# HGRN2 head outputs: transposes moved to a PSUM bank of their own and deferred to the next pair's forget-gate slot

A Trainium2 kernel in raw Bass, reviewed for correctness before it was run.

## The reference

~~~python
import jax, jax.numpy as jnp
from jax import lax
import numpy as np
D_MODEL = 2048
BATCH = 1
SEQ = 256
DEPTH = 1
CHUNK = 64
EPS = 1e-6
ATTN_HEADS = 16
ATTN_KV_HEADS = 2
ATTN_HEAD_DIM = 64
ATTN_GROUP = ATTN_HEADS // ATTN_KV_HEADS
ATTN_WIDTH = ATTN_HEADS * ATTN_HEAD_DIM
ATTN_KV_WIDTH = ATTN_KV_HEADS * ATTN_HEAD_DIM
WINDOW = 128
WINDOW_CHUNKS = WINDOW // CHUNK
HG_WIDTH = D_MODEL - ATTN_WIDTH
HG_EXPAND = 128
HG_HEADS = HG_WIDTH // HG_EXPAND
HG_KEY_DIM = HG_EXPAND
HG_VAL_DIM = HG_WIDTH // HG_HEADS
HG_KEY_WIDTH = HG_HEADS * HG_KEY_DIM
D_MIX = ATTN_WIDTH + HG_WIDTH
D_FF = 5632
CONV_WIDTH = 3
SPLIT_SIZES = (ATTN_WIDTH, ATTN_KV_WIDTH, ATTN_KV_WIDTH, HG_KEY_WIDTH, HG_KEY_WIDTH, HG_WIDTH, HG_WIDTH)
SPLIT_POINTS = tuple(int(s) for s in np.cumsum(SPLIT_SIZES)[:-1])
D_IN_PROJ = int(sum(SPLIT_SIZES))
kernel_name = "hybrid_swa_hgrn2_convffn"
def rms_norm(x, gain):
    xf = x.astype(jnp.float32)
    y = xf * lax.rsqrt(jnp.mean(xf * xf, axis=-1, keepdims=True) + EPS)
    return (y * gain.astype(jnp.float32)).astype(x.dtype)
def alibi_slopes(n_heads):
    return jnp.asarray(np.array([2.0 ** (-8.0 * (h + 1) / n_heads) for h in range(n_heads)], dtype=np.float32))
def sliding_window_attention(q, k, v, q_gain, k_gain, sinks):
    B, S = q.shape[0], q.shape[1]
    nc = S // CHUNK
    qc = rms_norm(q.reshape(B, nc, CHUNK, ATTN_KV_HEADS, ATTN_GROUP, ATTN_HEAD_DIM), q_gain)
    kc = rms_norm(k.reshape(B, nc, CHUNK, ATTN_KV_HEADS, ATTN_HEAD_DIM), k_gain)
    vc = v.reshape(B, nc, CHUNK, ATTN_KV_HEADS, ATTN_HEAD_DIM)
    def band(t):
        tp = jnp.pad(t, ((0, 0), (WINDOW_CHUNKS - 1, 0), (0, 0), (0, 0), (0, 0)))
        return jnp.concatenate([tp[:, j:j + nc] for j in range(WINDOW_CHUNKS)], axis=2)
    kb, vb = band(kc), band(vc)
    scores = jnp.einsum('bnqhgd,bnkhd->bnhgqk', qc, kb).astype(jnp.float32) * (ATTN_HEAD_DIM ** -0.5)
    chunk_idx = jnp.arange(nc)
    q_pos = chunk_idx[:, None] * CHUNK + jnp.arange(CHUNK)[None, :]
    k_pos = (chunk_idx[:, None] - (WINDOW_CHUNKS - 1)) * CHUNK + jnp.arange(WINDOW)[None, :]
    dist = jnp.abs(q_pos[:, :, None] - k_pos[:, None, :]).astype(jnp.float32)
    valid = k_pos >= 0
    slopes = alibi_slopes(ATTN_HEADS).reshape(ATTN_KV_HEADS, ATTN_GROUP)
    scores = scores - slopes[None, None, :, :, None, None] * dist[None, :, None, None, :, :]
    scores = jnp.where(valid[None, :, None, None, None, :], scores, -1e30)
    sink = jnp.broadcast_to(sinks.astype(jnp.float32).reshape(1, 1, ATTN_KV_HEADS, ATTN_GROUP, 1, 1),
                            scores.shape[:-1] + (1,))
    probs = jax.nn.softmax(jnp.concatenate([scores, sink], axis=-1), axis=-1)[..., :-1]
    out = jnp.einsum('bnhgqk,bnkhd->bnqhgd', probs.astype(vb.dtype), vb)
    return out.reshape(B, S, ATTN_WIDTH)
def hgrn2(q, f, i, g, lower_bound, norm_gain):
    B, S = q.shape[0], q.shape[1]
    nc = S // CHUNK
    out_dtype = q.dtype
    qf = jax.nn.silu(q.astype(jnp.float32))
    forget = lower_bound + (1.0 - lower_bound) * jax.nn.sigmoid(f.astype(jnp.float32))
    kf = 1.0 - forget
    log_f = jnp.log(forget)
    def to_chunks(t, d):
        return t.reshape(B, nc, CHUNK, HG_HEADS, d).transpose(1, 0, 3, 2, 4)
    xs = (to_chunks(qf, HG_KEY_DIM), to_chunks(kf, HG_KEY_DIM),
          to_chunks(log_f, HG_KEY_DIM), to_chunks(i.astype(jnp.float32), HG_VAL_DIM))
    causal = jnp.tril(jnp.ones((CHUNK, CHUNK), dtype=bool))
    def step(state, inp):
        q_c, k_c, lf_c, v_c = inp
        b = jnp.cumsum(lf_c, axis=-2)
        rel = b[..., :, None, :] - b[..., None, :, :]
        decay = jnp.exp(jnp.where(causal[:, :, None], rel, -jnp.inf))
        scores = jnp.einsum('bhtd,bhsd,bhtsd->bhts', q_c, k_c, decay)
        intra = jnp.einsum('bhts,bhsv->bhtv', scores, v_c)
        inter = jnp.einsum('bhtd,bhdv->bhtv', q_c * jnp.exp(b), state)
        b_last = b[..., -1:, :]
        new_state = (jnp.exp(b_last)[..., 0, :, None] * state
                     + jnp.einsum('bhsd,bhsv->bhdv', k_c * jnp.exp(b_last - b), v_c))
        return new_state, intra + inter
    state0 = jnp.zeros((B, HG_HEADS, HG_KEY_DIM, HG_VAL_DIM), jnp.float32)
    _, ys = lax.scan(step, state0, xs)
    o = ys.transpose(1, 0, 3, 2, 4).reshape(B, S, HG_HEADS, HG_VAL_DIM)
    o = rms_norm(o, norm_gain)
    o = o * jax.nn.silu(g.astype(jnp.float32)).reshape(B, S, HG_HEADS, HG_VAL_DIM)
    return o.reshape(B, S, HG_WIDTH).astype(out_dtype)
def conv_ffn(h, w_up, conv_w, conv_b, w_down):
    S = h.shape[1]
    u = h @ w_up
    up = jnp.pad(u, ((0, 0), (CONV_WIDTH - 1, 0), (0, 0)))
    u = sum(conv_w[j] * up[:, j:j + S] for j in range(CONV_WIDTH)) + conv_b
    a, b = jnp.split(u, 2, axis=-1)
    return (jax.nn.silu(a) * b) @ w_down
def setup_inputs(seed: int = 0) -> dict:
    key = jax.random.key(seed)
    ks = jax.random.split(key, 16)
    nrm = jax.random.normal
    return {
        "x": nrm(ks[0], (BATCH, SEQ, D_MODEL), jnp.float32),
        "attn_norm": 1.0 + 0.02 * nrm(ks[1], (DEPTH, D_MODEL), jnp.float32),
        "w_in": nrm(ks[2], (DEPTH, D_MODEL, D_IN_PROJ), jnp.float32) * D_MODEL ** -0.5,
        "q_norm": 1.0 + 0.02 * nrm(ks[3], (DEPTH, ATTN_HEAD_DIM), jnp.float32),
        "k_norm": 1.0 + 0.02 * nrm(ks[4], (DEPTH, ATTN_HEAD_DIM), jnp.float32),
        "attn_sinks": 0.5 * nrm(ks[5], (DEPTH, ATTN_HEADS), jnp.float32),
        "hg_lb_logits": 0.5 * nrm(ks[6], (DEPTH + 1, HG_KEY_WIDTH), jnp.float32),
        "hg_norm": 1.0 + 0.02 * nrm(ks[7], (DEPTH, HG_VAL_DIM), jnp.float32),
        "w_out": nrm(ks[8], (DEPTH, D_MIX, D_MODEL), jnp.float32) * D_MIX ** -0.5,
        "ffn_norm": 1.0 + 0.02 * nrm(ks[9], (DEPTH, D_MODEL), jnp.float32),
        "w_ffn_up": nrm(ks[10], (DEPTH, D_MODEL, 2 * D_FF), jnp.float32) * D_MODEL ** -0.5,
        "ffn_conv_w": nrm(ks[11], (DEPTH, CONV_WIDTH, 2 * D_FF), jnp.float32) * CONV_WIDTH ** -0.5,
        "ffn_conv_b": 0.01 * nrm(ks[12], (DEPTH, 2 * D_FF), jnp.float32),
        "w_ffn_down": nrm(ks[13], (DEPTH, D_FF, D_MODEL), jnp.float32) * D_FF ** -0.5,
    }
def reference(x, attn_norm, w_in, q_norm, k_norm, attn_sinks, hg_lb_logits, hg_norm, w_out,
              ffn_norm, w_ffn_up, ffn_conv_w, ffn_conv_b, w_ffn_down):
    lower_bounds = jnp.cumsum(jax.nn.softmax(hg_lb_logits.astype(jnp.float32), axis=0), axis=0)
    for l in range(DEPTH):
        h = rms_norm(x, attn_norm[l])
        p = h @ w_in[l]
        aq, ak, av, hq, hf, hi, hg = jnp.split(p, SPLIT_POINTS, axis=-1)
        attn_out = sliding_window_attention(aq, ak, av, q_norm[l], k_norm[l], attn_sinks[l])
        hg_out = hgrn2(hq, hf, hi, hg, lower_bounds[l], hg_norm[l])
        mix = jnp.concatenate([attn_out, hg_out], axis=-1)
        x = x + mix @ w_out[l]
        h = rms_norm(x, ffn_norm[l])
        x = x + conv_ffn(h, w_ffn_up[l], ffn_conv_w[l], ffn_conv_b[l], w_ffn_down[l])
    return x
_drawn_inputs = setup_inputs
def setup_inputs(seed=0):
    import zlib
    import numpy as np
    out = dict(_drawn_inputs(seed))
    spreads = {}
    factors = {'attn_norm': 3.967,
     'q_norm': 8.0,
     'k_norm': 8.0,
     'attn_sinks': 8.0,
     'hg_norm': 6.236,
     'ffn_norm': 11.593,
     'ffn_conv_b': 24.499}
    for name, (base, spread) in spreads.items():
        noise = np.random.default_rng([zlib.crc32(name.encode()), seed]).standard_normal(out[name].shape)
        drawn = base * np.exp(spread * noise) if base else spread * noise
        out[name] = __import__('jax').numpy.asarray(drawn.astype(out[name].dtype))
    for name, factor in factors.items():
        out[name] = (out[name] * factor).astype(out[name].dtype)
    return out
~~~

## The kernel before

This version passed the check below.

Parts that the change does not touch are left out, as marked.

~~~python
import concourse.bass as bass
from concourse import mybir
from contextlib import ExitStack
F32 = mybir.dt.float32
F32R = mybir.dt.float32r
I32 = mybir.dt.int32
ACT = mybir.ActivationFunctionType
ALU = mybir.AluOpType
AX = mybir.AxisListType.X
P = 128
D_MODEL, SEQ, CHUNK = 2048, 256, 64
EPS = 1e-6
HEADS, KV_HEADS, HEAD_DIM = 16, 2, 64
HG_HEADS, HG_DIM = 8, 128
D_FF, CONV = 5632, 3
KT = D_MODEL // P
KT_FF = D_FF // P
TT = SEQ // P
RING = 4
HALF_UNIT = 512
FREE = 1
BANK_PAIRS = 2
GC = 256
GT = 512
Q_GROUPS = HEADS * HEAD_DIM // GC
PAIRS = HG_HEADS // 2
COL_Q, COL_KV = 0, HEADS * HEAD_DIM
COL_HQ = COL_KV + 2 * KV_HEADS * HEAD_DIM
COL_HF = COL_HQ + HG_HEADS * HG_DIM
COL_HI = COL_HF + HG_HEADS * HG_DIM
COL_HG = COL_HI + HG_HEADS * HG_DIM
BLOCK = 4
LEVELS = [4, 8, 16, 32, 64]
MASKED_LEVELS = LEVELS[:-1]
NARROW = 32
NL = len(LEVELS)
HALF = P // 2
UP_GROUPS = D_FF // GC
OUT_GROUPS = D_MODEL // GT
COLUMN_TILES = [slice(0, HALF), slice(HALF, P)]
NARROW_TILES = [slice(k, k + NARROW) for k in range(0, P, NARROW)]
CHUNKS = KT // 4
Q_F0 = 1 + Q_GROUPS
QUADS_OUT = KT // 8
Q_OUT = Q_F0 + 4 * PAIRS
Q_UP = Q_OUT + QUADS_OUT * OUT_GROUPS
Q_DOWN = Q_UP + 2 * UP_GROUPS
DOWN_UNITS = KT_FF // 2
G_OUT = 0
G_UP = G_OUT + OUT_GROUPS
G_DOWN = G_UP + 2 * UP_GROUPS
KEYS = 2 * P
PENALTIES = 12
FAR = -1e34
ROW = P * 4
EXP_MAX = 2.0 ** 62
FORGET_MIN = 2.0 ** -63
def hybrid_layer(nc, x, attn_norm, w_in, q_norm, k_norm, sinks, lb_logits, hg_norm, w_out,
                 ffn_norm, w_up, conv_w, conv_b, w_down, out):
    ctx = ExitStack()
    with ctx:
        def sb(name, shape, dt=F32):
            return ctx.enter_context(nc.sbuf_tensor(name, shape, dt))
        def sem(name):
            return ctx.enter_context(nc.semaphore(name))
# ... lines 66 to 82 left out
        N_SMALL = 2 * HG_HEADS + 3 + 2 * KT
        N_CONV = 2 * D_FF // P
# ... lines 85 to 96 left out
        X_GAIN = [0, KT]
        LB = 2 * KT
        Q_GAIN = LB + 2 * HG_HEADS
        K_GAIN = Q_GAIN + 1
        HG_GAIN = Q_GAIN + 2
        C_BIAS = N_SMALL
# ... lines 103 to 124 left out
        U = sb_at(place, "U", [P, 2, SEQ + 2])
        C = sb_at(place, "C", [P, 2, 2, SEQ])
# ... lines 127 to 129 left out
        FE = sb_at(place, "FE", [P, 2, SEQ])
        setup_place = list(place)
        QE = sb_at(place, "QE", [P, 2, SEQ])
        GE = sb_at(place, "GE", [P, TT, GC])
        OG = sb_at(place, "OG", [P, TT, 2, P])
        V = sb_at(place, "V", [P, TT, 2 * P])
        SG = sb_at(place, "SG", [P, 2 * SEQ])
        SQ = sb_at(place, "SQ", [P, 2 * SEQ])
        RS = sb_at(place, "RS", [P, 2 * SEQ])
        ST = sb_at(place, "ST", [P, 2, 3, P])
        shared = list(place)
        K = sb_at(place, "K", [P, 2, SEQ])
        LF = sb_at(place, "LF", [P, 2 * SEQ])
        B = sb_at(place, "B", [P, 2 * SEQ])
        XK = sb_at(place, "XK", [P, NL, 2 * SEQ])
        QB = sb_at(place, "QB", [P, 2 * SEQ])
        KB = sb_at(place, "KB", [P, 2 * SEQ])
        twice_centre = sb_at(place, "twice_centre", [P, 2 * SEQ // BLOCK])
        ahead_of_e = list(place)
        E = sb_at(place, "E", [P, NL + 1, 2, 2 * SEQ // 2])
# ... lines 150 to 155 left out
        QN = sb_at(place, "QN", [P, 2, SEQ])
        PR = sb_at(place, "PR", [P, 4, KEYS])
        top = sb_at(place, "top", [P, 4, TT])
        place = list(setup_place)
        PT = sb_at(place, "PT", [P, 2, 2, 2, 2, P])
# ... lines 161 to 167 left out
        bank = [ctx.enter_context(nc.psum_tensor(f"bank{i}", [P, 512], F32)) for i in range(8)]
# ... lines 169 to 213 left out
        o_made, o_squared, o_ln, o_rs = sem("o_made"), sem("o_squared"), sem("o_ln"), sem("o_rs")
        o_gated, o_turned, hg_hi, hg_lo = sem("o_gated"), sem("o_turned"), sem("hg_hi"), sem("hg_lo")
        u_cleared, tap2, tap1, tap0 = sem("u_cleared"), sem("tap2"), sem("tap1"), sem("tap0")
        silu_a, ab_made, gated_hi, gated_lo = (
# ... lines 218 to 223 left out
        w_out_v = w_out.rearrange("(k p) n -> p k n", p=P)
        w_up_v = w_up.rearrange("(k p) n -> p k n", p=P)
        w_down_v = w_down.rearrange("(k p) n -> p k n", p=P)
        x_v = x.rearrange("(t p) n -> p t n", p=P)
        out_v = out.rearrange("(t p) n -> p t n", p=P)
        def pair_of(group):
            b = 2 * ((group + 1) % BANK_PAIRS)
            return bank[b], bank[b + 1]
        bank_x = [bank[4], bank[5], bank[6], bank[7], bank[1], bank[2], bank[3], bank[4]]
        X_BANKS = 7
        bank_rows = bank[5]
        bank_s, bank_p = bank[2:4], bank[4:6]
        low_banks, high_banks = [bank[0], bank[6]], [bank[1], bank[7]]
        banks_att = [high_banks if quad % 2 else low_banks for quad in range(Q_F0 + 1)]
        banks_o_att = [banks_att[3][0], banks_att[4][0], bank_s[0], bank_s[1]]
        bank_k_mean = bank[6]
        head_means = [banks_att[g + 1][1][:, 0:8].rearrange("p (a t b) -> p a t b", a=2, t=TT)
                      for g in range(Q_GROUPS)]
        banks_f = [None] + [low_banks if j % 2 else high_banks for j in range(1, PAIRS)]
        banks_q = [high_banks if j % 2 else low_banks for j in range(PAIRS)]
        bank_ig = [high_banks] + banks_f[1:]
        bank_scores = [bank[2:4], bank[4:6]]
        bank_o = bank[4]
        IG_QUADS = [Q_F0 + 4 * j + c for j in range(PAIRS) for c in (2, 3)]
        OF_I, OF_G = slice(0, GC), slice(GC, 2 * GC)
        CROSS, WITHIN = slice(P, 2 * P), 2 * P
        def loads_until(quad):
            if isinstance(quad, int):
                return quad + 1 + sum(q <= quad for q in IG_QUADS)
            return quad + 1 + len(IG_QUADS)
        def level_columns(l):
            return l // 4, (l % 4) * P
        def halves(ap, width):
            v = ap.rearrange("p (n two w) -> p n two w", two=2, w=width)
            return v[:, :, 0, :], v[:, :, 1, :]
        block = ctx.enter_context(nc.Block())
        @block.sync
        def _(sp):
            def load_unit(quad, i, view, row, rows_n, col, cols_n):
                sp.wait_ge(units_split, quad * RING + i + 1)
                sp.dma_start(raw[:, i, :].rearrange("p (k n) -> p k n", k=rows_n),
                             view[:, row:row + rows_n, bass.ds(col, cols_n)]).then_inc(loaded[i], 16)
            def load_channels(quad, view, col):
                for i in range(RING):
                    load_unit(quad, i, view, 4 * i, 4, col, GC)
# ... lines 269 to 295 left out
            load_channels(Q_F0 + 1, w_in_v, COL_HQ)
            with sp.Fori(0, PAIRS - 1) as j:
                load_i_and_g(j * 4 + Q_F0 + 2, j)
                load_channels(j * 4 + Q_F0 + 4, w_in_v, j * GC + COL_HF + GC)
                load_channels(j * 4 + Q_F0 + 5, w_in_v, j * GC + COL_HQ + GC)
            load_i_and_g(Q_OUT - 2, PAIRS - 1)
            with sp.Fori(0, OUT_GROUPS) as n:
                for c in range(QUADS_OUT):
# ... lines 304 to 360 left out
        def _(act):
# ... lines 362 to 423 left out
            def spread_row(n):
                act.wait_ge(row_spread, n + 1)
                act.activation(x_rms_row[:, :], bank[6][:, 0:SEQ], ACT.Identity, scale=float(HG_DIM))\
                    .then_inc(row_made, 1)
            spread_row(0)
# ... lines 429 to 450 left out
            def copy_halves(quad, n, banks):
# ... lines 452 to 454 left out
                elif n <= Q_GROUPS:
                    act.wait_ge(w_in_taken, n + 1)
                else:
                    act.wait_ge(halves_added, n - Q_GROUPS)
                for b in range(2):
# ... lines 460 to 488 left out
                scale_of_queries(g)
                if g:
                    copy_pt(g - 1)
                if g >= 2:
                    att_mix_hi(g - 2)
                exponentials(g, 0)
                exponentials(g, 1)
                make_hi(quad + 1, 2)
                exponentials(g, 2)
                exponentials(g, 3)
                copy_halves(quad, g + 1, banks_att[quad])
                make_hi(quad + 1, 3)
            copy_halves(1, 0, banks_att[1])
            make_hi(2, 3)
            for g in range(Q_GROUPS):
                attention(g, g + 2)
            def sigmoid_exp(taken, src):
                act.wait_ge(w_in_taken, taken)
                act.activation(SG[:, :], src, ACT.Exp, scale=-1.0).then_inc(sg_exp, 1)
            def hg_mix_hi(j):
                act.wait_ge(o_turned, j + 1)
                act.activation(mix[:, 2 * j + KT // 2:2 * j + 2 + KT // 2, 0:SEQ],
                               bank_o[:, :].rearrange("p (a t) -> p a t", a=2),
                               ACT.Identity, scale=cols[:, HG_GAIN:HG_GAIN + 1]).then_inc(hg_hi, 1)
            def sigmoid_rest(n):
                act.wait_ge(sg_clamped, n + 1)
                act.activation(SG[:, :], SG[:, :], ACT.Ln, bias=1.0).then_inc(sg_ln, 1)
                act.wait_ge(sg_ln, n + 1)
                act.activation(SG[:, :], SG[:, :], ACT.Exp, scale=-1.0).then_inc(sg_made, 1)
            def q_slot(j, quad, attention_ends=False):
                sigmoid_exp(Q_F0 + 2 * j + 1, SG[:, :])
                make_hi(quad + 1, 0)
                sigmoid_rest(j * 3)
                if attention_ends:
                    copy_pt(Q_GROUPS - 1)
                act.wait_ge(sg_made, j * 3 + 1)
                for h in range(2):
                    act.activation(FE[:, h, :], SG[:, h * SEQ:(h + 1) * SEQ], ACT.Identity,
                                   scale=one_lb[:, bass.ds(j * 2 + h, 1)],
                                   bias=lb[:, bass.ds(j * 2 + h, 1)]).then_inc(forget_scaled, 1)
                make_hi(quad + 1, 1)
                if attention_ends:
                    att_mix_hi(Q_GROUPS - 2)
                else:
                    hg_mix_hi(j - 1)
                act.wait_ge(forget_made, j + 1)
                act.activation(LF[:, :], FE[:, :, :].rearrange("p a t -> p (a t)"), ACT.Ln)\
                    .then_inc(log_made, 1)
                make_hi(quad + 1, 2)
                if attention_ends:
                    att_mix_hi(Q_GROUPS - 1)
                copy_halves(quad, Q_GROUPS + 2 * j + 1, banks_q[j])
                make_hi(quad + 1, 3)
                act.wait_ge(exponents_made, j * 2 + 1)
                e = E[:, 0:4, :, :]
                act.activation(e, e, ACT.Exp).then_inc(decays_made, 1)
            def i_slot(j, quad):
                sigmoid_exp(Q_F0 + 2 * j + 2, QE[:, :, :].rearrange("p a t -> p (a t)"))
                make_hi(quad + 1, 0)
                act.wait_ge(exponents_made, j * 2 + 2)
                act.activation(E[:, NL, 1, :].rearrange("p (h t) -> p h t", h=2),
                               halves(B[:, :], P)[1], ACT.Exp)
                act.activation(E[:, 4:NL, :, :], E[:, 4:NL, :, :], ACT.Exp)
                act.activation(E[:, NL, 0, :], E[:, NL, 0, :], ACT.Exp)
                make_hi(quad + 1, 1)
                act.activation(KB[:, :], QB[:, :], ACT.Exp, scale=-0.5)
                act.activation(QB[:, :], QB[:, :], ACT.Exp, scale=0.5).then_inc(decays_made, 1)
# ... lines 556 to 561 left out
            def f_slot_of_next(j, quad, last=False):
                act.wait_ge(units_used, (quad + 1) * RING)
                for t in range(TT):
                    done = act.activation(V[:, t, :], bank_ig[j][t][:, OF_I], ACT.Identity, scale=ss[:, t:t + 1])
                done.then_inc(v_made, 1)
                act.wait_ge(silu_q, j + 1)
                act.wait_ge(negated, 1)
                for t in range(TT):
                    done = act.activation(SG[:, t * GC:(t + 1) * GC], bank_ig[j][t][:, OF_G], ACT.Exp,
                                          scale=neg_ss[:, t:t + 1])
                done.then_inc(sg_exp, 1)
                make_hi(quad + 1, 0)
                sigmoid_rest(j * 3 + 2)
                make_hi(quad + 1, 1)
                act.wait_ge(o_made, j + 1)
                for n in range(TT * 2):
                    done = act.activation(SQ[:, n * P:(n + 1) * P], bank_o[:, n * P:(n + 1) * P], ACT.Square,
                                          accum_out=o_ss[:, n:n + 1])
                done.then_inc(o_squared, 1)
                act.wait_ge(o_squared, j + 1)
                act.activation(o_ss[:, :], o_ss[:, :], ACT.Ln, scale=1.0 / HG_DIM, bias=eps[:, :])\
                    .then_inc(o_ln, 1)
                act.wait_ge(o_ln, j + 1)
                act.activation(o_ss[:, :], o_ss[:, :], ACT.Exp, scale=-0.5).then_inc(o_rs, 1)
                make_hi(quad + 1, 2)
                if not last:
                    copy_halves(quad, Q_GROUPS + 2 * j + 2, banks_f[j + 1])
                make_hi(quad + 1, 3)
            q_slot(0, Q_F0 + 1, attention_ends=True)
            for j in range(PAIRS - 1):
                i_slot(j, j * 4 + Q_F0 + 2)
                g_slot(j, j * 4 + Q_F0 + 3)
                f_slot_of_next(j, j * 4 + Q_F0 + 4)
                q_slot(j + 1, j * 4 + Q_F0 + 5)
            i_slot(PAIRS - 1, Q_OUT - 2)
            g_slot(PAIRS - 1, Q_OUT - 1)
            f_slot_of_next(PAIRS - 1, Q_OUT, last=True)
            hg_mix_hi(PAIRS - 1)
            def second_norm(n):
                act.wait_ge(groups_evacuated, G_OUT + n + 1 + BANK_PAIRS)
                c = slice(n * GT, (n + 1) * GT)
                for t in range(TT):
                    act.activation(squares[:, t, c], xt[:, t, c], ACT.Square,
                                   accum_out=ss_part[:, t, n:n + 1]).then_inc(x_squared, 1)
                for t in range(TT):
                    second_hi_round(n, t, (CHUNKS + n) * TT + t, bank[4 + t])
            for i in range(RING):
                make_hi(Q_OUT + 2, i)
# ... lines 610 to 673 left out
        def _(dve):
# ... lines 675 to 724 left out
            for b in (2, 3):
                last = dve.memset(bank[b][:, KEYS:], 0.0)
            last.then_inc(banks_cleared, 1)
            dve.memset(head_mean[:, :], 0.0).then_inc(mean_cleared, 1)
# ... lines 729 to 732 left out
            dve.wait_ge(rows_transposed, 1)
            dve.tensor_copy(cols[:, 0:KT], bank[0][:, 0:KT]).then_inc(cols_made, 1)
            dve.wait_ge(cols_made, 1)
            first_lo(0)
# ... lines 737 to 787 left out
            dve.wait_ge(row_made, 1)
            take(0, bank[0], FE[:, :, :])
            make_lo(1, 3)
            make_lo(2, 0)
# ... lines 792 to 848 left out
                    .then_inc(att_lo, 1)
            def attention(g, quad):
                make_lo(quad + 1, 0)
                if g >= 2:
                    att_mix_lo(g - 2)
                bias_and_max(g, 0)
                make_lo(quad + 1, 1)
                bias_and_max(g, 1)
                make_lo(quad + 1, 2)
                scale_p(g, 0)
                if g < Q_GROUPS - 1:
                    add_halves(g + 1, banks_att[quad], QN).then_inc(w_in_taken, 1)
                else:
                    take_halves(Q_GROUPS, banks_att[quad], SG[:, :].rearrange("p (a t) -> p a t", a=2))
                scale_p(g, 1)
                make_lo(quad + 1, 3)
            for g in range(Q_GROUPS):
                attention(g, g + 2)
            def hg_mix_lo(j):
                dve.wait_ge(hg_hi, j + 1)
                rows_of = slice(2 * j + KT // 2, 2 * j + 2 + KT // 2)
                dve.scalar_tensor_tensor(mix[:, rows_of, SEQ:2 * SEQ],
                                         bank_o[:, :].rearrange("p (a t) -> p a t", a=2),
                                         cols[:, HG_GAIN:HG_GAIN + 1], mix[:, rows_of, 0:SEQ].bitcast(F32),
                                         ALU.mult, ALU.subtract).then_inc(hg_lo, 1)
            def clamp(n):
                dve.wait_ge(sg_exp, n + 1)
                dve.tensor_scalar(SG[:, :], SG[:, :], EXP_MAX, None, ALU.min).then_inc(sg_clamped, 1)
            def left_exponents(l):
                w = (LEVELS + [P])[l]
                b_left, _ = halves(B[:, :], w)
                r = b_left[:, :, w - 1:w].broadcast_to([P, SEQ // w, w])
                return dve.tensor_tensor(E[:, l, 0, :].rearrange("p (n w) -> p n w", w=w), r, b_left,
                                         ALU.subtract)
            def right_exponents(l):
                w = LEVELS[l]
                b_left, b_right = halves(B[:, :], w)
                r = b_left[:, :, w - 1:w].broadcast_to([P, SEQ // w, w])
                return dve.tensor_tensor(E[:, l, 1, :].rearrange("p (n w) -> p n w", w=w), b_right, r,
                                         ALU.subtract)
            def scale_k(l):
                w = LEVELS[l]
                k_left, _ = halves(K[:, :, :].rearrange("p a t -> p (a t)"), w)
                x_left, _ = halves(XK[:, l, :], w)
                return dve.tensor_tensor(x_left, k_left, E[:, l, 0, :].rearrange("p (n w) -> p n w", w=w),
                                         ALU.mult)
            def scale_q(l):
                w = (LEVELS + [P])[l]
                _, q_right = halves(QE[:, :, :].rearrange("p a t -> p (a t)"), w)
                e = E[:, l, 1, :].rearrange("p (n w) -> p n w", w=w)
                return dve.tensor_tensor(e, q_right, e, ALU.mult)
            def q_slot(j, quad, attention_ends=False):
                clamp(j * 3)
                make_lo(quad + 1, 0)
                dve.wait_ge(forget_scaled, j * 2 + 2)
                fe = FE[:, :, :].rearrange("p a t -> p (a t)")
                dve.tensor_scalar(fe, fe, FORGET_MIN, None, ALU.max).then_inc(forget_made, 1)
                dve.wait_ge(forget_made, j + 1)
                dve.tensor_scalar(K[:, :, :].rearrange("p a t -> p (a t)"), fe, -1.0, 1.0,
                                  ALU.mult, ALU.add).then_inc(k_made, 1)
                make_lo(quad + 1, 1)
                if attention_ends:
                    att_mix_lo(Q_GROUPS - 2)
                    dve.wait_ge(masks_made, 1)
                else:
                    hg_mix_lo(j - 1)
                dve.wait_ge(log_made, j + 1)
                dve.tensor_tensor_scan(B[:, :], tile_start[:, :], LF[:, :], 0.0, ALU.mult, ALU.add)\
                    .then_inc(sum_made, 1)
                make_lo(quad + 1, 2)
                dve.wait_ge(sum_made, j + 1)
                for l in range(4):
                    left_exponents(l)
                    last = right_exponents(l)
                last.then_inc(exponents_made, 1)
                if attention_ends:
                    att_mix_lo(Q_GROUPS - 1)
                take_halves(Q_GROUPS + 2 * j + 1, banks_q[j], QE[:, :, :])
                make_lo(quad + 1, 3)
                in_blocks = B[:, :].rearrange("p (n w) -> p n w", w=BLOCK)
                centre = twice_centre[:, :].rearrange("p (n w) -> p n w", w=1)
                dve.tensor_tensor(centre, in_blocks[:, :, 1:2], in_blocks[:, :, 2:3], ALU.add)\
                    .then_inc(centre_made, 1)
                for l in range(4, NL):
                    left_exponents(l)
                    right_exponents(l)
                left_exponents(NL)
                dve.wait_ge(centre_made, j + 1)
# ... lines 937 to 990 left out
                gather_scores(j, 0)
                make_lo(quad + 1, 2)
                gather_scores(j, 1)
                make_lo(quad + 1, 3)
            def f_slot_of_next(j, quad, last=False):
                clamp(j * 3 + 2)
                make_lo(quad + 1, 0)
                dve.wait_ge(sg_made, j * 3 + 3)
                for t in range(TT):
                    last_of = dve.scalar_tensor_tensor(GE[:, t, :], bank_ig[j][t][:, OF_G], ss[:, t:t + 1],
                                                       SG[:, t * GC:(t + 1) * GC], ALU.mult, ALU.mult)
                last_of.then_inc(silu_g, 1)
                make_lo(quad + 1, 1)
                dve.wait_ge(o_rs, j + 1)
                dve.wait_ge(silu_g, j + 1)
                for t in range(TT):
                    for h in range(2):
                        n = t * 2 + h
                        last_of = dve.scalar_tensor_tensor(OG[:, t, h, :], bank_o[:, n * P:(n + 1) * P],
                                                           o_ss[:, n:n + 1], GE[:, t, h * P:(h + 1) * P],
                                                           ALU.mult, ALU.mult)
                last_of.then_inc(o_gated, 1)
                make_lo(quad + 1, 2)
                if not last:
                    take_halves(Q_GROUPS + 2 * j + 2, banks_f[j + 1], SG[:, :].rearrange("p (a t) -> p a t", a=2))
                make_lo(quad + 1, 3)
            q_slot(0, Q_F0 + 1, attention_ends=True)
            for j in range(PAIRS - 1):
                i_slot(j, j * 4 + Q_F0 + 2)
                g_slot(j, j * 4 + Q_F0 + 3)
                f_slot_of_next(j, j * 4 + Q_F0 + 4)
                q_slot(j + 1, j * 4 + Q_F0 + 5)
            i_slot(PAIRS - 1, Q_OUT - 2)
            g_slot(PAIRS - 1, Q_OUT - 1)
            f_slot_of_next(PAIRS - 1, Q_OUT, last=True)
            hg_mix_lo(PAIRS - 1)
            def add_to_x(group, units, n):
                dve.wait_ge(units_used, units + RING)
                c = bass.ds(n * GT, GT)
                for t in range(TT):
                    last = dve.tensor_tensor(xt[:, t, c], xt[:, t, c], pair_of(group)[t][:, :], ALU.add)
                last.then_inc(groups_evacuated, 1)
            def second_norm(n):
                for t in range(TT):
                    second_lo_round(n, t, (CHUNKS + n) * TT + t, bank[4 + t])
            for i in range(RING):
                make_lo(Q_OUT + 2, i)
# ... lines 1038 to 1095 left out
            for t in range(TT):
                if t == 0:
                    dve.wait_ge(first_tile_done, OUT_GROUPS)
                else:
                    dve.wait_ge(units_used, Q_DOWN * RING + OUT_GROUPS * DOWN_UNITS + RING)
                dve.tensor_tensor(xt[:, t, c], xt[:, t, c], pair_of(G_DOWN + OUT_GROUPS - 1)[t][:, :], ALU.add)\
                    .then_inc(last_added, 1)
        @block.tensor
        def _(pe):
            def transpose(dst, src, n=P):
                return pe.transpose(dst, src, ident[0:n, 0:n])
            def keep_busy(times):
                for _ in range(times):
                    pe.matmul(bank[7][:, 0:P], all_mean[:, :], all_mean[:, :], start=True, stop=True)
            def turn_x(n, t):
                for i in range(2):
# ... lines 1112 to 1115 left out
            def second_norm(n):
# ... lines 1117 to 1119 left out
                for t in range(TT):
                    for i in range(4):
                        last = transpose(bank[4 + t][:, i * P:(i + 1) * P],
                                         xt[:, t, (4 * n + i) * P:(4 * n + i + 1) * P])
                    last.then_inc(x_transposed, 1)
            def unit_channels(quad, i, banks):
# ... lines 1126 to 1140 left out
                if i % 2 == 0:
                    high(i == 0, False)
                    last = low(False, False)
                else:
                    low(False, False)
                    last = high(False, i == RING - 1)
# ... lines 1147 to 1181 left out
            pe.wait_ge(gains_loaded, 16)
            transpose(bank[0][:, 0:KT], rows[0:KT, 0, :], KT).then_inc(rows_transposed, 1)
            keep_busy(3)
            pe.wait_ge(x_loaded[0], 16)
# ... lines 1186 to 1190 left out
            def first_unit(i):
                for k in range(4):
                    if k == 0:
                        pe.wait_ge(h_lo, 2 * i + 1)
                        if i == 0:
                            pe.wait_ge(half_split, 1)
                        else:
                            pe.wait_ge(units_split, i + 1 + RING)
                    if k == 2:
                        pe.wait_ge(h_lo, 2 * i + 2)
                        if i == 0:
                            pe.wait_ge(units_split, 1 + RING)
                    last = k_tile_w_in(i, 4 * i + k, k, bank[0])
                last.then_inc(units_used, 1)
            for n in range(X_BANKS, KT // 2):
# ... lines 1206 to 1220 left out
            def spread_rms(n):
                pe.wait_ge(x_diag, (n + 1) * TT)
                pe.matmul(bank[6][:, 0:SEQ], all_mean[:, :], rms_diag[:, :, :].rearrange("p t c -> p (t c)"),
                          start=True, stop=True).then_inc(row_spread, 1)
            unit_channels(1, 0, banks_att[1])
# ... lines 1226 to 1235 left out
            def scores(g):
# ... lines 1237 to 1242 left out
                for pair in range(2):
                    for t in range(TT):
                        at = pair * KEYS + t * P
                        for half in range(2):
                            r = rows_of[half]
                            for c in range(2):
                                queries = slice(t * P + c * CHUNK, t * P + (c + 1) * CHUNK)
                                first_key = (CHUNK + c * CHUNK) if t else 0
                                last = pe.matmul(bank_s[half][c * CHUNK:(c + 1) * CHUNK, at:at + P],
                                                 QN[r, pair, queries],
# ... lines 1253 to 1291 left out
            def attention(g, quad):
# ... lines 1293 to 1299 left out
                if g:
                    turn_p(g - 1)
                else:
                    pe.wait_ge(vt_made, 1)
                mean_of_queries(g)
                if g >= 2:
                    times_v(g - 2)
                scores(g)
                unit_channels(quad, 2, dst)
                unit_channels(quad, 3, dst)
            for g in range(Q_GROUPS):
                attention(g, g + 2)
            def unit_i_and_g(quad, i, j, u):
                pe.wait_ge(units_split, quad * RING + i + 1 + RING)
                for t in range(TT):
                    for k in range(2):
                        hi, lo = w_hi[:, i, k * GT:(k + 1) * GT], w_lo[:, i, k * GT:(k + 1) * GT]
                        x_hi = hs[:, 2 * u + k, t * P:(t + 1) * P]
                        x_lo = hs[:, 2 * u + k, SEQ + t * P:SEQ + (t + 1) * P]
                        o = bank_ig[j][t][:, :]
                        pe.matmul(o, x_hi, hi, start=(u == 0 and k == 0), stop=False)
                        pe.matmul(o, x_hi, lo, start=False, stop=False)
                        last = pe.matmul(o, x_lo, hi, start=False, stop=(2 * u + k == KT - 1))
                last.then_inc(units_used, 1)
            def q_slot(j, quad):
                pe.wait_ge(silu_g, j)
                for i in range(RING):
                    unit_channels(quad, i, banks_q[j])
                    if i == 0:
                        turn_output(j - 1)
            def i_slot(j, quad):
                pe.wait_ge(w_in_taken, Q_F0 + 2 * j + 1)
                for i in range(RING):
                    unit_i_and_g(quad, i, j, i)
            def head_scores():
                for h in range(2):
                    tile = slice(h * P, (h + 1) * P)
                    pe.matmul(bank_scores[h][1][:, CROSS], E[:, NL, 0, tile], E[:, NL, 1, tile],
                              start=True, stop=True)
                for h in range(2):
                    for t in range(TT):
                        token, right = h * SEQ + t * P, (h * TT + t) * HALF
                        b, at = level_columns(NL - 1)
                        at += t * HALF
                        pe.matmul(bank_scores[h][b][COLUMN_TILES[t], at:at + HALF],
                                  XK[:, NL - 1, token:token + HALF],
                                  E[:, NL - 1, 1, right:right + HALF], start=True, stop=True)
                for l in reversed(range(NL - 1)):
                    b, at_l = level_columns(l)
                    for h in range(2):
                        for t in range(TT):
                            token, right = h * SEQ + t * P, (h * TT + t) * HALF
                            at = at_l + t * HALF
                            for s in COLUMN_TILES if 2 * LEVELS[l] > NARROW else NARROW_TILES:
                                q = slice(s.start // 2, s.stop // 2)
                                pe.matmul(bank_scores[h][b][s, at + q.start:at + q.stop],
                                          XK[:, l, token + s.start:token + s.stop],
                                          E[:, l, 1, right + q.start:right + q.stop], start=True, stop=True)
                for h in range(2):
                    for t in range(TT):
                        token, at = h * SEQ + t * P, WITHIN + t * P
                        for s in NARROW_TILES:
                            last = pe.matmul(bank_scores[h][1][s, at + s.start:at + s.stop],
                                             KB[:, token + s.start:token + s.stop],
                                             QB[:, token + s.start:token + s.stop], start=True, stop=True)
                    last.then_inc(levels_made, 1)
            def g_slot(j, quad):
                unit_i_and_g(quad, 0, j, RING)
                unit_i_and_g(quad, 1, j, RING + 1)
                unit_i_and_g(quad, 2, j, RING + 2)
                pe.wait_ge(q_scaled, j + 1)
                if j:
                    pe.wait_ge(hg_lo, j)
                else:
                    pe.wait_ge(att_lo, Q_GROUPS)
                head_scores()
                unit_i_and_g(quad, 3, j, RING + 3)
            def output(j):
                pe.wait_ge(st_made, j * 2 + 2 + FREE)
                pe.wait_ge(v_made, j + 1)
                for h in range(2):
                    v = slice(h * P, (h + 1) * P)
                    o = [bank_o[:, (t * 2 + h) * P:(t * 2 + h + 1) * P] for t in range(TT)]
                    pe.matmul(o[0], ST[:, h, 0, :], V[:, 0, v], start=True, stop=True)
                    pe.matmul(o[1], ST[:, h, 2, :], V[:, 0, v], start=True, stop=False)
                    last = pe.matmul(o[1], ST[:, h, 1, :], V[:, 1, v], start=False, stop=True)
                last.then_inc(o_made, 1)
            def turn_output(j):
                pe.wait_ge(o_gated, j + 1)
                for h in range(2):
                    for t in range(TT):
                        last = transpose(bank_o[:, (h * TT + t) * P:(h * TT + t + 1) * P], OG[:, t, h, :])
                last.then_inc(o_turned, 1)
            def f_slot_of_next(j, quad):
                pe.wait_ge(w_in_taken, Q_F0 + 2 * j + 2)
                for i in range(RING):
                    unit_channels(quad, i, banks_f[j + 1])
                    if i == 1:
                        output(j)
            pe.wait_ge(w_in_taken, Q_F0)
            pe.wait_ge(att_ln, Q_GROUPS + 1)
            pe.wait_ge(att_lo, 2)
            unit_channels(Q_F0 + 1, 0, banks_q[0])
            unit_channels(Q_F0 + 1, 1, banks_q[0])
            turn_p(Q_GROUPS - 1)
            times_v(Q_GROUPS - 2)
            unit_channels(Q_F0 + 1, 2, banks_q[0])
            times_v(Q_GROUPS - 1)
            unit_channels(Q_F0 + 1, 3, banks_q[0])
            for j in range(PAIRS - 1):
                i_slot(j, j * 4 + Q_F0 + 2)
                g_slot(j, j * 4 + Q_F0 + 3)
                f_slot_of_next(j, j * 4 + Q_F0 + 4)
                q_slot(j + 1, j * 4 + Q_F0 + 5)
            i_slot(PAIRS - 1, Q_OUT - 2)
            g_slot(PAIRS - 1, Q_OUT - 1)
            pe.wait_ge(att_lo, Q_GROUPS)
            pe.wait_ge(st_made, 2 * PAIRS - 1 + FREE)
            for n in range(OUT_GROUPS):
                pe.wait_ge(groups_evacuated, G_OUT + n + 1)
                for u in range(KT // 2):
                    if n == 0 and 2 * u >= KT // 2:
                        pe.wait_ge(hg_lo, u - KT // 4 + 1)
                    unit_tokens(Q_OUT + n * QUADS_OUT + u // RING, u % RING, G_OUT + n, mix, 2 * u, KT)
                    if n == 0 and u == 1:
                        output(PAIRS - 1)
                    if n == 0 and u == 3:
                        turn_output(PAIRS - 1)
                    if n and u == 1:
                        second_norm(n - 1)
            pe.wait_ge(groups_evacuated, G_UP + 1)
            for i in range(RING):
                pe.wait_ge(h_lo, (CHUNKS + i + 1) * TT)
                unit_channels(Q_UP, i, pair_of(G_UP))
                if i == 1:
                    second_norm(OUT_GROUPS - 1)
            pe.wait_ge(groups_evacuated, G_UP + 2)
            for i in range(RING):
                unit_channels(Q_UP + 1, i, pair_of(G_UP + 1))
                if i == 0:
                    spread_rms(1)
            with pe.Fori(1, UP_GROUPS) as g:
                for ab in range(2):
                    pe.wait_ge(groups_evacuated, g * 2 + ab + G_UP + 1)
                    for i in range(RING):
                        unit_channels(g * 2 + ab + Q_UP, i, pair_of(G_UP + ab))
            with pe.Fori(0, OUT_GROUPS // 2) as m:
                for v in range(2 * DOWN_UNITS):
# ... lines 1448 to 1454 left out
_INS = ["x", "attn_norm", "w_in", "q_norm", "k_norm", "attn_sinks", "hg_lb_logits", "hg_norm", "w_out",
        "ffn_norm", "w_ffn_up", "ffn_conv_w", "ffn_conv_b", "w_ffn_down"]
_LAYER = {"w_in", "w_out", "w_ffn_up", "ffn_conv_w", "w_ffn_down"}
def kernel(**inputs):
# ... lines 1459 to 1464 left out
    for name in _INS:
# ... lines 1466 to 1469 left out
        args.append(nc.dram_tensor(f"in_{name}_dram", a.shape, _mybir.dt.from_np(a.dtype),
                                   kind="ExternalInput").ap())
    out = nc.dram_tensor("out_dram", (SEQ, D_MODEL), _mybir.dt.float32, kind="ExternalOutput").ap()
# ... lines 1473 to 1476 left out
~~~

## The change

The transposed, gated head outputs move from `bank_o` (bank 4) to a separate `bank_turned` (bank 5). `turn_output(j - 1)` and the two `hg_mix` passes leave pair j's query slot and run in `f_slot_of_next(j)`, next to `output(j)`. This takes a TensorE wait and two PSUM evacuations out of the query slot, whose ScalarE and VectorE chain is long. The waits before `head_scores` and inside `turn_output` are rewritten for the two banks.

~~~diff
--- before.py
+++ after.py
@@ -242,9 +242,9 @@
         banks_f = [None] + [low_banks if j % 2 else high_banks for j in range(1, PAIRS)]
         banks_q = [high_banks if j % 2 else low_banks for j in range(PAIRS)]
         bank_ig = [high_banks] + banks_f[1:]
         bank_scores = [bank[2:4], bank[4:6]]
-        bank_o = bank[4]
+        bank_o, bank_turned = bank[4], bank[5]
         IG_QUADS = [Q_F0 + 4 * j + c for j in range(PAIRS) for c in (2, 3)]
         OF_I, OF_G = slice(0, GC), slice(GC, 2 * GC)
         CROSS, WITHIN = slice(P, 2 * P), 2 * P
         def loads_until(quad):
@@ -507,9 +507,9 @@
                 act.activation(SG[:, :], src, ACT.Exp, scale=-1.0).then_inc(sg_exp, 1)
             def hg_mix_hi(j):
                 act.wait_ge(o_turned, j + 1)
                 act.activation(mix[:, 2 * j + KT // 2:2 * j + 2 + KT // 2, 0:SEQ],
-                               bank_o[:, :].rearrange("p (a t) -> p a t", a=2),
+                               bank_turned[:, :].rearrange("p (a t) -> p a t", a=2),
                                ACT.Identity, scale=cols[:, HG_GAIN:HG_GAIN + 1]).then_inc(hg_hi, 1)
             def sigmoid_rest(n):
                 act.wait_ge(sg_clamped, n + 1)
                 act.activation(SG[:, :], SG[:, :], ACT.Ln, bias=1.0).then_inc(sg_ln, 1)
@@ -528,10 +528,8 @@
                                    bias=lb[:, bass.ds(j * 2 + h, 1)]).then_inc(forget_scaled, 1)
                 make_hi(quad + 1, 1)
                 if attention_ends:
                     att_mix_hi(Q_GROUPS - 2)
-                else:
-                    hg_mix_hi(j - 1)
                 act.wait_ge(forget_made, j + 1)
                 act.activation(LF[:, :], FE[:, :, :].rearrange("p a t -> p (a t)"), ACT.Ln)\
                     .then_inc(log_made, 1)
                 make_hi(quad + 1, 2)
@@ -582,8 +580,10 @@
                 act.activation(o_ss[:, :], o_ss[:, :], ACT.Ln, scale=1.0 / HG_DIM, bias=eps[:, :])\
                     .then_inc(o_ln, 1)
                 act.wait_ge(o_ln, j + 1)
                 act.activation(o_ss[:, :], o_ss[:, :], ACT.Exp, scale=-0.5).then_inc(o_rs, 1)
+                if j:
+                    hg_mix_hi(j - 1)
                 make_hi(quad + 1, 2)
                 if not last:
                     copy_halves(quad, Q_GROUPS + 2 * j + 2, banks_f[j + 1])
                 make_hi(quad + 1, 3)
@@ -867,9 +867,9 @@
             def hg_mix_lo(j):
                 dve.wait_ge(hg_hi, j + 1)
                 rows_of = slice(2 * j + KT // 2, 2 * j + 2 + KT // 2)
                 dve.scalar_tensor_tensor(mix[:, rows_of, SEQ:2 * SEQ],
-                                         bank_o[:, :].rearrange("p (a t) -> p a t", a=2),
+                                         bank_turned[:, :].rearrange("p (a t) -> p a t", a=2),
                                          cols[:, HG_GAIN:HG_GAIN + 1], mix[:, rows_of, 0:SEQ].bitcast(F32),
                                          ALU.mult, ALU.subtract).then_inc(hg_lo, 1)
             def clamp(n):
                 dve.wait_ge(sg_exp, n + 1)
@@ -909,10 +909,8 @@
                 make_lo(quad + 1, 1)
                 if attention_ends:
                     att_mix_lo(Q_GROUPS - 2)
                     dve.wait_ge(masks_made, 1)
-                else:
-                    hg_mix_lo(j - 1)
                 dve.wait_ge(log_made, j + 1)
                 dve.tensor_tensor_scan(B[:, :], tile_start[:, :], LF[:, :], 0.0, ALU.mult, ALU.add)\
                     .then_inc(sum_made, 1)
                 make_lo(quad + 1, 2)
@@ -1009,8 +1007,10 @@
                         last_of = dve.scalar_tensor_tensor(OG[:, t, h, :], bank_o[:, n * P:(n + 1) * P],
                                                            o_ss[:, n:n + 1], GE[:, t, h * P:(h + 1) * P],
                                                            ALU.mult, ALU.mult)
                 last_of.then_inc(o_gated, 1)
+                if j:
+                    hg_mix_lo(j - 1)
                 make_lo(quad + 1, 2)
                 if not last:
                     take_halves(Q_GROUPS + 2 * j + 2, banks_f[j + 1], SG[:, :].rearrange("p (a t) -> p a t", a=2))
                 make_lo(quad + 1, 3)
@@ -1324,10 +1324,8 @@
             def q_slot(j, quad):
                 pe.wait_ge(silu_g, j)
                 for i in range(RING):
                     unit_channels(quad, i, banks_q[j])
-                    if i == 0:
-                        turn_output(j - 1)
             def i_slot(j, quad):
                 pe.wait_ge(w_in_taken, Q_F0 + 2 * j + 1)
                 for i in range(RING):
                     unit_i_and_g(quad, i, j, i)
@@ -1368,9 +1366,11 @@
                 unit_i_and_g(quad, 1, j, RING + 1)
                 unit_i_and_g(quad, 2, j, RING + 2)
                 pe.wait_ge(q_scaled, j + 1)
                 if j:
-                    pe.wait_ge(hg_lo, j)
+                    pe.wait_ge(o_gated, j)
+                    if j > 1:
+                        pe.wait_ge(hg_lo, j - 1)
                 else:
                     pe.wait_ge(att_lo, Q_GROUPS)
                 head_scores()
                 unit_i_and_g(quad, 3, j, RING + 3)
@@ -1385,17 +1385,21 @@
                     last = pe.matmul(o[1], ST[:, h, 1, :], V[:, 1, v], start=False, stop=True)
                 last.then_inc(o_made, 1)
             def turn_output(j):
                 pe.wait_ge(o_gated, j + 1)
+                if j:
+                    pe.wait_ge(hg_lo, j)
                 for h in range(2):
                     for t in range(TT):
-                        last = transpose(bank_o[:, (h * TT + t) * P:(h * TT + t + 1) * P], OG[:, t, h, :])
+                        last = transpose(bank_turned[:, (h * TT + t) * P:(h * TT + t + 1) * P], OG[:, t, h, :])
                 last.then_inc(o_turned, 1)
             def f_slot_of_next(j, quad):
                 pe.wait_ge(w_in_taken, Q_F0 + 2 * j + 2)
                 for i in range(RING):
                     unit_channels(quad, i, banks_f[j + 1])
                     if i == 1:
+                        if j:
+                            turn_output(j - 1)
                         output(j)
             pe.wait_ge(w_in_taken, Q_F0)
             pe.wait_ge(att_ln, Q_GROUPS + 1)
             pe.wait_ge(att_lo, 2)
@@ -1421,8 +1425,9 @@
                     if n == 0 and 2 * u >= KT // 2:
                         pe.wait_ge(hg_lo, u - KT // 4 + 1)
                     unit_tokens(Q_OUT + n * QUADS_OUT + u // RING, u % RING, G_OUT + n, mix, 2 * u, KT)
                     if n == 0 and u == 1:
+                        turn_output(PAIRS - 2)
                         output(PAIRS - 1)
                     if n == 0 and u == 3:
                         turn_output(PAIRS - 1)
                     if n and u == 1:
~~~

## The check

The check is the build for the chip, then a run in the instruction-level simulator with its race detector on. The run must end, and the outputs must be finite and agree with the reference within bounds. The ways it can end:

A. it passes
B. a data race: two accesses to the same memory (SBUF, PSUM or DRAM) that nothing orders, a PSUM bank conflict among them
C. a semaphore race: a wait that different increments can meet, or an increment or clear that is not ordered with a wait and can change what the wait sees
D. deadlock or hang: instructions wait on each other for ever, whether the build finds the cycle, the simulator stops, or the run times out
E. NaN or inf turns up in an output or on the way
F. wrong values: finite, but they differ from the reference by more than the check allows
G. a read of memory that was never written or still holds another tile's data, or an access out of bounds
H. the build refuses the kernel: no space, an operand or instruction that the hardware rules do not allow, or a check of the builder such as low-precision accumulation
I. the chip stops the program with an error

## The review, before the run

Constants: RING = 4, Q_GROUPS = 4, Q_F0 = 5, PAIRS = 4, FREE = 1.

**Bank 5, the place that deserves the least trust.** It now has two uses per pair. `bank_scores = [bank[2:4], bank[4:6]]` makes it head 1's second score bank, holding level 4, `CROSS` and `WITHIN`. `bank_turned` makes it the transpose target.

TensorE order for j = 1:
- `g_slot(1, 12)` runs `head_scores()`, which fills banks 2 to 5, then unit 3 of that quad.
- `f_slot_of_next(1, 13)` runs unit 0, unit 1, `turn_output(0)`, then `output(1)`.

`turn_output(0)` overwrites all 512 columns of bank 5. Before that, VectorE's `gather_scores(1, 1)` must have read head 1's scores from it. The candidates for ordering the two are:
- `pe.wait_ge(o_gated, j + 1)` asks for 1, which VectorE gave in `f_slot_of_next(0)`, before the gather.
- `pe.wait_ge(hg_lo, j)` is skipped here. For later pairs it asks for a mix done one pair earlier, also before the gather.
- `pe.wait_ge(w_in_taken, Q_F0 + 2 * j + 2)` asks for 9, the query take of `q_slot(1)`, also before the gather.
- The weight wait of quad 13 unit 1 is `units_split` 13·4+1+1+4 = 58, if `unit_channels` waits as `unit_i_and_g` does. VectorE's `g_slot` ends with gather 0, `make_lo(quad + 1, 2)`, gather 1, `make_lo(quad + 1, 3)`. Splits 0 and 1 therefore come before both gathers, and 58 proves nothing about gather 1.
- `pe.wait_ge(st_made, j * 2 + 2 + FREE)`, here 5, is the wait that covers gather 1. It is the first line of `output(j)`, which is called after `turn_output(j - 1)`.

Nothing orders the transposes after the gather's reads. Before the change the transposes went to bank 4 in the query slot, and the first write after the gathers was `output`, behind `st_made`.

The same hole exists for j = 2 and j = 3. At j = 3 `turn_output(PAIRS - 2)` stands before `output(PAIRS - 1)`. The earlier `st_made` wait asks for 2·4−1+1 = 8, which covers `gather_scores(3, 0)` and banks 2 and 3 only. Gather 1 would be 9.

About three weight units of TensorE work lie between `head_scores` and the transposes, so in time the gather may often finish first. That is not a dependency. The Trainium skill's PSUM page also says that a TensorE write and a VectorE read in one bank and quadrant at once collide.

**Bank 4.** `head_scores` of pair j waits `o_gated` ≥ j, so the VectorE reads of `bank_o` are done, and ScalarE's Square before them through `o_rs`. `output(j)` waits `st_made`. Safe.

**Bank 5, other reuses.** `head_scores` for j > 1 waits `hg_lo` ≥ j−1, which covers the mix of pair j−2. For j = 1, `o_gated` ≥ 1 comes after gather (0, 1). `second_norm(0)` follows the `hg_lo` ≥ 4 wait at u = 7. Safe.

**`OG`.** VectorE writes pair j after `o_rs` j+1, hence after `o_made` j+1. TensorE raises that after `turn_output(j - 1)` has read the old `OG`. Safe.

**`o_ss`.** ScalarE rewrites it after `o_made` j+1, which follows TensorE's `o_gated` ≥ j wait. Safe.

**Counts and deadlock.** `o_turned`, `hg_hi` and `hg_lo` still reach 4. In the last slot, TensorE issues `turn_output(2)`, then `output(3)`, and ScalarE's `hg_mix_hi(2)` waits for `o_turned` 3. `turn_output(3)` then needs `o_gated` 4 and `hg_lo` 3, both from VectorE's last f slot. No cycle.

**Shapes and numerics.** The transposes are still [128, 128] fp32 blocks, and the view and gain are unchanged. The projection still waits `hg_lo` 1 to 4 before it reads the `mix` rows. No new unwritten read.

Chances: A 7%, B 86%, C 1%, D 1%, E 0.5%, F 3%, G 0.5%, H 0.5%, I 0.5%.

Forecast: B.

## The result

The version failed with a data race.

~~~text
PsumBankConflict: PSUM bank conflict (core 0): PE WRITE(bank5) and the earlier DVE READ(bank5) both use PSUM bank 5, partitions 0-31, and nothing orders them: the earlier instruction is DVE instruction #307 and engine PE is only synchronized with DVE instructions through #295. Two engines may not access one 2048-byte PSUM bank within the same 32-partition quadrant at the same time, reads included and whether or not their bytes overlap (here partitions 0-127 on DVE and 0-127 on PE): the bank is one single-ported RAM per partition and the hardware does not arbitrate. On trn2 the NEFF runs to completion and NRT reports TRAINIUM_NC_ERROR_TYPE_PSUM_COLLISION (NRT_EXEC_COMPLETED_WITH_ERR, code 1004), a colliding read can return corrupted data and a colliding Activation or DVE write is mostly dropped; measured for every pairing of a PE write, an Activation read or write and a DVE read or write in one block, clean across quadrants and across banks. Order the two with a semaphore wait, or put them on different banks. (neuron-cc's scheduler fences such pairs, in a pass concourse does not run; Tile serializes the accesses to each PSUM bank.)
Prior Instruction I-2867 : DVE TensorCopy out=[dt.float32@ST_64_set+640:[[768, 128], [1, 128]]] in=[dt.float32@bank5_set+128:[[512, 128], [1, 128]]] 
Current Instruction I-5077 :  PE Matmult wait:S[o_gated]>=1 out=[dt.float32@bank5_set:[[512, 128], [1, 128]]] in=[dt.float32@ident_set:[[128, 128], [1, 128]], dt.float32@OG_59_set:[[512, 128], [1, 128]]] start_tensor_calc=True stop_tensor_calc=True is_transpose=True tile_size=(128, 128) tile_position=(0, 0) 
~~~

## Why

**The fault.** Bank 5 now has two uses per pair. `bank_scores = [bank[2:4], bank[4:6]]` makes it the second score bank of head 1, and the change makes it `bank_turned`. The change also moves `turn_output(j - 1)` from pair j's query slot, before `head_scores()` of pair j, to `f_slot_of_next(j)` (for pair 3, to the first group of the output projection), after it. In the new place, pair j's scores may still be waiting in bank 5 for VectorE to gather.

**Which instructions met.**
- The TensorE instruction waits `S[o_gated]>=1`. In `turn_output` that is `j + 1`, so it is `turn_output(0)`, called from `f_slot_of_next(1, …)`. It reads `OG` at offset 0 and writes bank 5 at column 0, so it is the first of the four transposes.
- The VectorE instruction copies from bank 5 at column 128, the start of `CROSS`, to `ST` at element 640. With `ST` shaped `[P, 2, 3, P]`, 640 = 384 + 256 is head 1, block 2.
- It is pair 1's gather. Pair 0's gather stands before the `o_gated` increment of `f_slot_of_next(0, …)` in VectorE's order, so the wait covers it. Pair 2's scores do not exist yet.

**Why nothing orders them.**
- The wait on `o_gated` ≥ 1 is met in VectorE's previous forget slot.
- `if j: pe.wait_ge(hg_lo, j)` inside `turn_output` is skipped at j = 0.
- `pe.wait_ge(w_in_taken, Q_F0 + 2 * j + 2)` asks for 9, a take in VectorE's query slot.
- Of quad 13's four weight splits, VectorE makes number 2 between the two gathers and number 3 after both. TensorE has run only units 0 and 1.

The covering wait is `pe.wait_ge(st_made, j * 2 + 2 + FREE)`, which is 5 at j = 1. It is the first line of `output(j)`, and the code calls `turn_output(j - 1)` just before `output(j)`. The tool says the same in numbers: the read is VectorE instruction #307, and TensorE is synchronized only through #295. Which instruction #295 is, the message does not show.

**Repair, not run.** Put the missing wait in front of the call in both places:

~~~python
if j:
    pe.wait_ge(st_made, j * 2 + 2 + FREE)
    turn_output(j - 1)
output(j)
~~~

and `pe.wait_ge(st_made, 2 * PAIRS + FREE)` before `turn_output(PAIRS - 2)`. That is a real ordering, since the count comes from VectorE's work on the scores. The same wait already follows a few transposes later, and in VectorE's order both gathers precede the mix that needs `o_turned`, so the earlier wait should add no cycle.

Two other repairs would not do:
- Calling `output(j)` first would open a hole on `OG`. VectorE rewrites `OG` after `o_rs`, which follows `o_made`, and the transposes of the old `OG` would then come after `o_made`.
- An unconditional wait inside `turn_output(j)` for the next pair's count, 2j + 5, would ask for 11 at j = 3. `output(PAIRS - 1)` asks for 9, the highest value any printed `st_made` wait uses.

**Lines that play no part.** The moved `hg_mix_hi` and `hg_mix_lo` calls, and the new `o_gated` and `hg_lo` waits before `head_scores()`, concern other pairs of accesses on banks 4 and 5.

**Not settled.** The run stopped at pair 1. By reading, pairs 2 and 3 have the same hole: before `turn_output(PAIRS - 2)` the highest `st_made` wait is for 8, one short of 9. The body of `gather_scores`, and so where it raises `st_made`, is left out; its meaning is inferred from the waits. Whether another fault lies behind this one is not shown.

## On a chip

Yes, if the two overlap in time: the Trainium skill's PSUM page says that a TensorE write and a VectorE read in one bank and quadrant raise a collision error, status 1004, and that the read may return wrong data. From the code, transposes that land before the gather would also put head outputs into `ST` in place of scores. Whether the accesses do meet, with unit 3 of the previous quad and units 0 and 1 of the next between `head_scores()` and the transposes, is not shown.

## The review in hindsight

The forecast was right, and so were the place and the first trip. The deciding step was to list the waits that might order `turn_output(0)` after the gather and to work out what each asks for on that trip. It then noticed that the only covering one, `st_made` ≥ 5, "is the first line of `output(j)`, which is called after `turn_output(j - 1)`". The tool's message names that pair: a VectorE copy from bank 5 into `ST` for head 1, and a transpose from `OG` that waits only for `o_gated` ≥ 1.

The review also counted the weight splits: if `unit_channels`, whose waits are left out, waits as `unit_i_and_g` does, TensorE's wait of 58 reaches only a split made before both gathers. Without that count, the weight units between `head_scores()` and the transposes could pass for an ordering.

Its paragraph on `OG` holds as well, and it is what rules out the tempting repair of swapping the two calls. The claims for pairs 2 and 3 are readings of the code that the run did not reach.

## What to carry to other kernels

When a write moves to another PSUM bank and to a later point in its engine's order, list every other use of that bank, above all those between the old point and the new one, and find for each earlier use by another engine a wait that covers it and stands before the write. A covering wait in the next helper called is one call too late. Give each wait its value for the first trip, where an `if j:` may skip it. Work queued in between is time and not order, and the PSUM page lets no two engines use one bank and quadrant at once.
